# A change to a kernel

A Trainium2 kernel in Tile. Each change is traced through the code before it is run; then its result is given, and at the end why.

## The inputs

From the reference program:

~~~python
D_MODEL = 2048
BATCH = 1
SEQ = 256
DEPTH = 1
CHUNK = 64
Q_BLOCK = 128
SB_HEAD_DIM = 128
SB_WIDTH = D_MODEL // 4
SB_HEADS = SB_WIDTH // SB_HEAD_DIM
FOX_HEAD_DIM = 128
FOX_WIDTH = D_MODEL // 4
FOX_HEADS = FOX_WIDTH // FOX_HEAD_DIM
RWKV_HEAD_DIM = 64
RWKV_WIDTH = D_MODEL // 2
RWKV_HEADS = RWKV_WIDTH // RWKV_HEAD_DIM
DECAY_LORA = 64
AAA_LORA = 64
GATE_LORA = 160
RWKV_IN = 3 * RWKV_WIDTH + DECAY_LORA + AAA_LORA + GATE_LORA
N_BRANCHES = 3
N_IN = 3 * SB_WIDTH + 3 * FOX_WIDTH + FOX_HEADS + RWKV_IN + N_BRANCHES * D_MODEL
D_FF = 4 * D_MODEL
RMS_EPS = 1e-6
RWKV_GN_EPS = 64e-5
kernel_name = 'hybrid_sb_fox_rwkv7_block'
_drawn_inputs = setup_inputs
def setup_inputs(seed: int = 0) -> dict:
    key = jax.random.key(seed)
    ks = jax.random.split(key, 24)
    L, D = DEPTH, D_MODEL
    def nrm(k, shape, scale):
        return jax.random.normal(k, shape, jnp.float32) * scale
    return {
        'x': nrm(ks[0], (BATCH, SEQ, D), 1.0),
        'norm_mix_pre': 1.0 + nrm(ks[1], (L, D), 0.05),
        'norm_mix_post': 1.0 + nrm(ks[2], (L, D), 0.05),
        'norm_mlp_pre': 1.0 + nrm(ks[3], (L, D), 0.05),
        'norm_mlp_post': 1.0 + nrm(ks[4], (L, D), 0.05),
        'w_in': nrm(ks[5], (L, D, N_IN), D ** -0.5),
        'b_forget': 1.0 + nrm(ks[6], (L, FOX_HEADS), 0.5),
        'rwkv_mu': jax.random.uniform(ks[7], (L, RWKV_IN), jnp.float32),
        'rwkv_w0': nrm(ks[8], (L, RWKV_WIDTH), 0.5),
        'rwkv_w_up': nrm(ks[9], (L, DECAY_LORA, RWKV_WIDTH), 0.5 * DECAY_LORA ** -0.5),
        'rwkv_a0': nrm(ks[10], (L, RWKV_WIDTH), 0.1),
        'rwkv_a_up': nrm(ks[11], (L, AAA_LORA, RWKV_WIDTH), 0.5 * AAA_LORA ** -0.5),
        'rwkv_g_up': nrm(ks[12], (L, GATE_LORA, RWKV_WIDTH), GATE_LORA ** -0.5),
        'rwkv_k_k': 0.85 + nrm(ks[13], (L, RWKV_WIDTH), 0.05),
        'rwkv_k_a': 1.0 + nrm(ks[14], (L, RWKV_WIDTH), 0.05),
        'rwkv_r_k': nrm(ks[15], (L, RWKV_HEADS, RWKV_HEAD_DIM), 0.1),
        'rwkv_ln_w': 1.0 + nrm(ks[16], (L, RWKV_WIDTH), 0.05),
        'rwkv_ln_b': nrm(ks[17], (L, RWKV_WIDTH), 0.01),
        'w_branch_a': nrm(ks[18], (L, SB_WIDTH, D), SB_WIDTH ** -0.5),
        'w_branch_b': nrm(ks[19], (L, FOX_WIDTH, D), FOX_WIDTH ** -0.5),
        'w_branch_c': nrm(ks[20], (L, RWKV_WIDTH, D), RWKV_WIDTH ** -0.5),
        'w_out': nrm(ks[21], (L, D, D), D ** -0.5),
        'w_mlp_up': nrm(ks[22], (L, D, D_FF), D ** -0.5),
        'w_mlp_down': nrm(ks[23], (L, D_FF, D), D_FF ** -0.5),
    }
def setup_inputs(seed=0):
    import zlib
    import numpy as np
    out = dict(_drawn_inputs(seed))
    spreads = {}
    factors = {'rwkv_k_k': 52.361, 'rwkv_ln_w': 2.799, 'rwkv_ln_b': 25.048}
    for name, (base, spread) in spreads.items():
        noise = np.random.default_rng([zlib.crc32(name.encode()), seed]).standard_normal(out[name].shape)
        drawn = base * np.exp(spread * noise) if base else spread * noise
        out[name] = __import__('jax').numpy.asarray(drawn.astype(out[name].dtype))
    for name, factor in factors.items():
        out[name] = (out[name] * factor).astype(out[name].dtype)
    return out
~~~

## The kernel

This version passes the check below. Parts that the changes do not touch are left out, as marked.

~~~python
import math
from contextlib import ExitStack
import numpy as np
import concourse.bass as bass
import concourse.tile as tile
from concourse import mybir
from concourse._compat import with_exitstack
F32 = mybir.dt.float32
F32R = mybir.dt.float32r
AF = mybir.ActivationFunctionType
ALU = mybir.AluOpType
AX = mybir.AxisListType
PSUM = bass.MemoryType.PSUM
T = 256
D = 2048
KT = 16
AHEAD = 1
SHARE = 0.62
HALF = 1024
EPS = 1e-6
CE = -0.5 * math.exp(-0.5)
GN_EPS = 64e-5
ATT_SCALE = 128.0 ** -0.5
PC = {}
_c = 0
for _n, _w in (("g1", 16), ("g3", 16), ("mu", 27), ("w0", 8), ("a0", 8),
               ("ka", 8), ("kk", 8), ("rk", 8), ("lnw", 8), ("lnb", 8), ("bf", 1)):
    PC[_n] = _c
    _c += _w
NPAR = _c
MU_R, MU_K, MU_V, MU_X, MU_Y, MU_Z = 0, 8, 16, 24, 25, 26
CC = {}
_c = 0
for _n, _w in (("ident", 128), ("ones", 128), ("bones", 128), ("trig", 128), ("mst", 128),
               ("madd", 128), ("cen", 128), ("scm", 128), ("scan", 256)):
    CC[_n] = (_c, _w)
    _c += _w
NCON = _c
@with_exitstack
def hybrid_block(ctx, tc, xt, x, gains, params, consts, lora, gup, wst, out):
    nc = tc.nc
    V, A, G, PE = nc.vector, nc.scalar, nc.gpsimd, nc.tensor
    cpool = ctx.enter_context(tc.tile_pool(name="cpool", bufs=1))
    wpool = ctx.enter_context(tc.tile_pool(name="wpool", bufs=1))
    pkpool = ctx.enter_context(tc.tile_pool(name="pkpool", bufs=1))
    tpool = ctx.enter_context(tc.tile_pool(name="tpool", bufs=1))
    pg = ctx.enter_context(tc.tile_pool(name="pg", bufs=1, space=PSUM))
    pm = ctx.enter_context(tc.tile_pool(name="pm", bufs=1, space=PSUM))
    uid = [0]
    def nm(s):
        uid[0] += 1
        return f"{s}_{uid[0]}"
    def gps():
        return pg.tile([128, 512], F32, tag="gps", name=nm("gps"), bufs=4)
    def mps():
        return pm.tile([128, 512], F32, tag="mps", name=nm("mps"), bufs=4)
    def pk():
        return pkpool.tile([128, 512], F32R, tag="pk", name=nm("pk"), bufs=24)
    def tmp(n=T):
        return tpool.tile([128, T], F32, tag="tmp", name=nm("tmp"), bufs=3)
    ident = cpool.tile([128, 128], F32, name="ident")
    par = cpool.tile([128, NPAR], F32, name="par")
    def C(name, r=slice(0, 128), lo=0, hi=None):
        c0, w = CC[name]
        if name == "ident":
            return ident[r, lo:w if hi is None else hi]
        return con[r, c0 - 128 + lo:c0 - 128 + (w if hi is None else hi)]
    def P(name, i=0, r=slice(0, 128)):
        return par[r, PC[name] + i:PC[name] + i + 1]
    done = {}
    mix = [None]
    wait = [None]
    fin = [False]
    credit = [0.0]
    def step():
        if mix[0] is None or fin[0] or (wait[0] is not None and wait[0] not in done):
            return False
        wait[0] = None
        try:
            r = next(mix[0])
        except StopIteration:
            fin[0] = True
            return False
        if isinstance(r, tuple):
            if r[0] == "need":
                wait[0] = r[1]
                return True
            credit[0] -= r[1]
            return r[0] != "stage"
        credit[0] -= r
        return True
    def tick(f=1.0):
        credit[0] = min(credit[0] + f * SHARE, 1.5)
        while credit[0] > 0 and step():
            pass
    wpos = [0]
    wq = []
    side = []
    def wraw(n=None):
        raw = wpool.tile([128, HALF], F32, tag="raw", name=nm("raw"), bufs=3)
        nc.sync.dma_start(out=raw, in_=wst[wpos[0] if n is None else n])
        if n is None:
            wpos[0] += 1
        return raw
    def wsplit(raw):
        hi = wpool.tile([128, HALF], F32R, tag="whi", name=nm("whi"), bufs=3)
        lo = wpool.tile([128, HALF], F32R, tag="wlo", name=nm("wlo"), bufs=3)
        A.activation(hi, raw, AF.Copy)
        V.tensor_tensor(lo, raw, hi.bitcast(F32), ALU.subtract)
        wq.append((hi, lo))
    def wnext():
        while len(wq) < 1 + AHEAD and wpos[0] < wst.shape[0]:
            wsplit(wraw())
            if side:
                side.pop(0)()
        return wq.pop(0)
    def gemm(ps, hi, lo, pks, first, last, tick=lambda: None):
        n = len(pks)
        for i in range(n - 1 if last else n):
            PE.matmul(ps, hi[:, i * 128:i * 128 + 128], pks[i], start=first and i == 0, stop=False)
            if i == 5:
                tick()
        for i in range(n):
            PE.matmul(ps[:, 0:T], lo[:, i * 128:i * 128 + 128], pks[i][:, 0:T], start=False, stop=False)
        if last:
            PE.matmul(ps, hi[:, (n - 1) * 128:n * 128], pks[n - 1], start=False, stop=True)
        tick()
    def unit(pks):
        ps = gps()
        for h in range(2):
            hi, lo = wnext()
            gemm(ps, hi, lo, pks[8 * h:8 * h + 8], h == 0, h == 1, tick)
        return ps
    def tok(pks, lag=1):
        ps = [gps(), gps()]
        n = len(pks)
        kept = []
        def prod(hl, k0, tt):
            for w, parts in ((hl[0], (0, T)), (hl[1], (0,))):
                for k in (k0, k0 + 1):
                    for part in parts:
                        c = part + tt * 128
                        PE.matmul(ps[tt], pks[k][:, c:c + 128], w[:, (k - k0) * 512:(k - k0) * 512 + 512],
                                  start=k == 0 and part == 0 and w is hl[0], stop=w is hl[1] and k == n - 1)
        for k0 in range(0, n, 2):
            hl = wnext()
            if k0 >= n - 2 * lag:
                prod(hl, k0, 0)
                kept.append((hl, k0))
                tick()
                continue
            for w, parts in ((hl[0], (0, T)), (hl[1], (0,))):
                for k in (k0, k0 + 1):
                    for tt in range(2):
                        for part in parts:
                            c = part + tt * 128
                            PE.matmul(ps[tt], pks[k][:, c:c + 128], w[:, (k - k0) * 512:(k - k0) * 512 + 512],
                                      start=k == 0 and part == 0 and w is hl[0], stop=False)
                    if w is hl[1] or k == k0:
                        tick(0.7 if w is hl[0] else 0.5)
        yield ps[0]
        for hl, k0 in kept:
            prod(hl, k0, 1)
            tick()
        yield ps[1]
    def evac(ps, dst):
        b = tmp()
        A.activation(b, ps[:, T:2 * T], AF.Copy)
        V.tensor_tensor(dst, ps[:, 0:T], b, ALU.add)
    def split(src, dst, scale=None):
        if scale is None:
            A.activation(dst[:, 0:T], src, AF.Copy)
            V.tensor_tensor(dst[:, T:], src, dst[:, 0:T].bitcast(F32), ALU.subtract)
        else:
            A.activation(dst[:, 0:T], src, AF.Copy, scale=scale)
            V.scalar_tensor_tensor(dst[:, T:], src, scale, dst[:, 0:T].bitcast(F32), ALU.mult, ALU.subtract)
    def rsqrt(y, m, t):
        A.activation(t, m, AF.Ln)
        A.activation(y, t, AF.Exp, scale=-0.5)
        V.tensor_tensor(t, y, y, ALU.mult)
        V.tensor_tensor(t, t, m, ALU.mult)
        V.tensor_scalar(t, t, -0.5, 1.5, ALU.mult, ALU.add)
        V.tensor_tensor(y, y, t, ALU.mult)
    p1 = ExitStack()
    rp = p1.enter_context(tc.tile_pool(name="rp", bufs=1))
    con = rp.tile([128, NCON - 128], F32, name="con")
    def g1(w=T):
        return rp.tile([128, T], F32, tag="g1", name=nm("g1"), bufs=21)
    dum = cpool.tile([128, 1], F32, name="dum")
    G.memset(dum, 0.0)
    A.activation(dum, dum, AF.Tanh)
    X0 = rp.tile([128, KT, T], F32, tag="SC", name="x0", bufs=1)
    A6 = rp.tile([128, 6, T], F32, tag="b6", name="a6", bufs=1)
    nc.scalar.dma_start(out=par, in_=params)
    raws = {}
    for a, b, n in ((0, 2, 0), (2, 4, 2), (4, 8, 4), (8, 16, 1)):
        nc.scalar.dma_start(out=X0[:, a:b, :], in_=xt[:, a:b, :])
        raws[n] = wraw(n)
    side.append(lambda: nc.sync.dma_start(out=con, in_=consts[:, 128:]))
    side.append(lambda: nc.sync.dma_start(out=ident, in_=consts[:, 0:128]))
    cst = cpool.tile([128, 4], F32, name="cst")
    for i, v in enumerate((CE, GN_EPS, -0.5)):
        G.memset(cst[:, i:i + 1], v)
    omu = cpool.tile([128, 27], F32, name="omu")
    wah = cpool.tile([128, 24], F32, name="wah")
    oka = cpool.tile([128, 8], F32, name="oka")
# ... lines 207 to 210 left out
    def xsplit(k):
        if k < 8:
            u = rp.tile([128, 512], F32R, tag="BK", name=nm("xpk"), bufs=8)
        elif k < 13:
            u = rp.tile([128, 512], F32R, tag="AX", name=nm("xpk"), bufs=5)
        else:
            u = pk()
        split(X0[:, k, :], u, P("g1", k))
        xpk.append(u)
    def first(n):
        wsplit(raws.pop(n) if n in raws else wraw(n))
        return wq.pop()
    qb = [gps() for _ in range(3)]
    for h in range(2):
# ... lines 225 to 235 left out
        for j in w:
            for i in range(8):
                PE.matmul(qb[j][:, 0:T], w[j][1][:, i * 128:i * 128 + 128], xpk[8 * h + i][:, 0:T], start=False,
                          stop=h == 1 and i == 7)
    wpos[0] = 6
    rstd = rp.tile([128, T], F32, tag="cs", name="rstd1", bufs=1)
    def norm():
        for i in range(8):
            xf = X0[:, 2 * i:2 * i + 2, :]
            if i == 0:
                A.activation(A6[:, 0:2, :], xf, AF.Square)
            else:
                b = 2 + 2 * (i % 2)
                A.activation(A6[:, b:b + 2, :], xf, AF.Square)
# ... lines 250 to 257 left out
    def normed(k):
        t = tmp()
        V.scalar_tensor_tensor(t, X0[:, k, :], P("g1", k), rstd, ALU.mult, ALU.mult)
        split(t, upk[k])
    qk = []
    for h in range(8):
        ps = qb[h] if h < 3 else unit(xpk)
        qk.append(g1())
        evac(ps, qk[h])
        if h == 3:
            norm()
        for i in range(h + 1) if h == 3 else [h] if h > 3 else []:
            V.tensor_tensor(qk[i], qk[i], rstd, ALU.mult)
        if h >= 3:
            for k in range(2 * h - 6, 2 * h - 4):
                normed(k)
    side.extend(lambda k=k: normed(k) for k in range(10, KT))
    done["sbq"], done["sbk"] = qk[:4], qk[4:]
    def sb_mix():
        yield ("need", "sb")
        q, k, v = done["sbq"], done["sbk"], done["sbv"]
        B = rp.tile([128, 2, 4, 384], F32, tag="SC", name="sbt", bufs=1)
        z, t = B[:, 0], B[:, 1]
        m0 = rp.tile([128, 4, 384], F32, tag="b6", name="sbm", bufs=1)
        for h in range(4):
            ps = mps()
            PE.matmul(ps[:, 0:256], k[h][:, 0:128], q[h], start=True, stop=True)
            PE.matmul(ps[:, 256:384], k[h][:, 128:256], q[h][:, 128:256], start=True, stop=True)
            A.activation(z[:, h, :], ps[:, 0:384], AF.Copy, scale=ATT_SCALE)
            yield 0.1
        for hp in range(2):
            hs = slice(2 * hp, 2 * hp + 2)
            V.tensor_scalar(m0[:, hs], z[:, hs], 0.0, None, ALU.min)
            V.scalar_tensor_tensor(t[:, hs], m0[:, hs], 2.0, z[:, hs], ALU.mult, ALU.subtract)
            A.activation(t[:, hs], t[:, hs], AF.Exp)
            yield 1.4
        A.activation(t, t, AF.Ln, bias=1.0)
        for hp in range(2):
            hs = slice(2 * hp, 2 * hp + 2)
            V.tensor_tensor(t[:, hs], m0[:, hs], t[:, hs], ALU.subtract)
            V.tensor_tensor(z[:, hs], t[:, hs], z[:, hs], ALU.subtract)
            for h in (2 * hp, 2 * hp + 1):
                for c in (0, 256):
# ... lines 301 to 333 left out
    def fox_mix():
        yield ("need", "fox")
        q, k, v, f = done["foxq"], done["foxk"], done["foxv"], done["zz"]
        R = slice(32, 36)
        W = rp.tile([128, 16 * 256], F32, tag="SC", name="foxt", bufs=1)
        F6 = rp.tile([128, 6, T], F32, tag="b6", name="foxf", bufs=1)
# ... lines 340 to 344 left out
        V.tensor_scalar(m0, lf, 0.0, None, ALU.min)
        V.scalar_tensor_tensor(lf, m0, 2.0, lf, ALU.mult, ALU.subtract)
        A.activation(lf, lf, AF.Exp)
        A.activation(lf, lf, AF.Ln, bias=1.0)
        V.tensor_tensor(m0, m0, lf, ALU.subtract)
        G.memset(one, 1.0)
        V.tensor_tensor_scan(lf, one, m0, 0.0, ALU.mult, ALU.add)
        for _ in range(4):
            yield ("stage", 0.5)
        ps = mps()
        for tt in range(2):
            PE.matmul(ps[:, tt * 4:tt * 4 + 4], lf[:, tt * 128:tt * 128 + 128], C("ident", R, 32, 36),
                      start=True, stop=True)
        sm = cpool.tile([128, 40], F32, name="foxsm")
        ct, mx, nm_, su, ri = (sm[:, 8 * i:8 * i + 8] for i in range(5))
        V.tensor_copy(ct, ps[:, 0:8])
        for hp in range(2):
            ps = mps()
            for i in range(2):
                PE.matmul(ps[:, i * 256:i * 256 + 256],
                          C("ident", R, 32 + 2 * hp + i, 33 + 2 * hp + i).to_broadcast([4, 128]), lf,
                          start=True, stop=True)
            A.activation(cb[:, 2 * hp:2 * hp + 2, :], ps.rearrange("p (a b) -> p a b", a=2), AF.Copy)
        yield 0.2
        for h in range(4):
            ps = mps()
            PE.matmul(ps[:, 0:128], q[h][:, 0:128], k[h][:, 0:128], start=True, stop=True)
            PE.matmul(ps[:, 128:384], q[h][:, 128:256], k[h], start=True, stop=True)
            V.scalar_tensor_tensor(w[:, h, 0:128], ps[:, 0:128], ATT_SCALE, cb[:, h, 0:128], ALU.mult, ALU.subtract)
            V.scalar_tensor_tensor(w[:, h, 128:384], ps[:, 128:384], ATT_SCALE, cb[:, h, :], ALU.mult, ALU.subtract)
            V.scalar_tensor_tensor(w[:, h, 0:128], w[:, h, 0:128], ct[:, h:h + 1], C("madd"), ALU.add, ALU.add)
            V.tensor_scalar(w[:, h, 128:256], w[:, h, 128:256], ct[:, 4 + h:5 + h], None, ALU.add)
# ... lines 377 to 389 left out
        for h in range(4):
            V.tensor_scalar(w[:, h, 0:128], w[:, h, 0:128], ri[:, h:h + 1], None, ALU.mult)
            V.tensor_scalar(w[:, h, 128:384], w[:, h, 128:384], ri[:, 4 + h:5 + h], None, ALU.mult)
            yield ("stage" if h == 3 else "go", 0.4)
        for h in range(4):
            ps = mps()
            for i in range(3):
                PE.transpose(ps[:, i * 128:i * 128 + 128], w[:, h, i * 128:i * 128 + 128], C("ident"))
            A.activation(pT[:, h, :], ps[:, 0:384], AF.Copy)
            yield ("stage", 0.1)
        out = []
# ... lines 401 to 409 left out
    def shift(ps, i, dst, n=128):
        b, t = tmp(), tmp()
        zp = rp.tile([128, T + 1], F32, tag="zp", name=nm("zp"), bufs=2)
        G.memset(zp[:, 0:1], 0.0)
        A.activation(b[0:n], ps[0:n, T:2 * T], AF.Copy)
        V.tensor_tensor(t[0:n], ps[0:n, 0:T], b[0:n], ALU.add)
        A.activation(zp[0:n, 1:T + 1], t[0:n], AF.Copy, scale=P("mu", i, slice(0, n)))
        V.scalar_tensor_tensor(dst, t[0:n], omu[0:n, i:i + 1], zp[0:n, 0:T], ALU.mult, ALU.add)
    yc = [None] * 8
    def rwkv_lora():
        yield ("need", "lora")
        xl, sy, zz = done["zx"], done["zy"], done["zz"]
        A.activation(xl[0:64], xl[0:64], AF.Tanh)
        sz = zz[0:32]
        for s in (sy, sz):
            A.activation(s, s, AF.Tanh, scale=0.5)
            V.tensor_scalar(s, s, 0.5, 0.5, ALU.mult, ALU.add)
        done["xl"], done["sy"], done["sz"] = xl, sy, sz
        yield 1.5
    def rwkv_half(hf):
        PR = range(4 * hf, 4 * hf + 4)
        xl, sy, sz = done["xl"], done["sy"], done["sz"]
        kn, kx = {}, {}
        B6 = rp.tile([128, 6, T], F32, tag="b6", name=nm("b6"), bufs=1)
        rin = [B6[:, i, :] for i in range(4)]
        lor = {}
        def lora_load(p):
            if p in PR:
                lor[p] = rp.tile([128, 128], F32, tag="lor", name=nm("lor"), bufs=2)
                nc.scalar.dma_start(out=lor[p], in_=lora[:, p * 128:p * 128 + 128])
        lora_load(PR[0])
        for i2 in range(2):
# ... lines 442 to 454 left out
            sq = rp.tile([128, 2, T], F32, tag="AX", name=nm("sq"), bufs=5)
# ... lines 456 to 466 left out
        SC = rp.tile([128, 32, 128], F32, tag="SC", name=nm("SC"), bufs=1)
        At, Bt, Kt, Xt, bon = {}, {}, {}, {}, {}
        ecol = rp.tile([128, 4, 4], F32, tag="ecol", name=nm("ecol"), bufs=2)
        for i, p in enumerate(PR):
# ... lines 471 to 475 left out
            lw = rp.tile([128, T], F32, tag="lw", name=nm("lw"), bufs=1)
            c = rp.tile([128, T], F32, tag="cs", name=nm("cs"), bufs=1)
            th = rp.tile([128, T], F32, tag="tha", name=nm("tha"), bufs=1)
            em = rp.tile([128, T], F32, tag="em", name=nm("em"), bufs=1)
            ep = rp.tile([128, 4, 65], F32, tag="ep", name=nm("ep"), bufs=1)
# ... lines 481 to 493 left out
            kn[p] = rp.tile([128, T], F32, tag="kkr", name=nm("kkr"), bufs=1)
            V.scalar_tensor_tensor(kn[p], kx[p], P("kk", p), rin[i], ALU.mult, ALU.mult)
            V.scalar_tensor_tensor(th, th, 1.0, em, ALU.add, ALU.mult)
            At[p] = rp.tile([128, 4, 128], F32, tag="AX", name=nm("At"), bufs=5)
            Bt[p] = rp.tile([128, 4, 128], F32, tag="BK", name=nm("Bt"), bufs=8)
# ... lines 499 to 527 left out
            Kt[p] = rp.tile([128, 4, 128], F32, tag="BK", name=nm("Kt"), bufs=8)
            A.activation(Kt[p], psk.rearrange("p (c t) -> p c t", c=4), AF.Copy)
            bon[p] = g1()
            V.tensor_tensor(bon[p], psb[:, 0:T], v, ALU.mult)
            yield ("stage", 1.6)
        for i2 in range(2):
            for p in PR[2 * i2:2 * i2 + 2]:
# ... lines 535 to 539 left out
                Xt[p] = rp.tile([128, 4, 128], F32, tag="AX", name=nm("Xt"), bufs=5)
                A.activation(Xt[p][64:128], ps[64:128].rearrange("p (c t) -> p c t", c=4), AF.Copy)
            yield ("stage", 0.2)
        U = rp.tile([64, 32, 32], F32, tag="b6", name=nm("U"), bufs=1)
        Ti = rp.tile([64, 32, 32], F32, tag="Ti", name=nm("Ti"), bufs=1)
        tp = rp.tile([64, T], F32, tag="kkr", name=nm("tp"), bufs=1)
# ... lines 546 to 559 left out
        TW = rp.tile([64, 32, 32], F32, tag="b6", name=nm("TW"), bufs=1)
        V.transpose(out=TW[0:32].rearrange("t l i -> t i l"), in_=Ti[0:32].rearrange("l t i -> l i t"))
# ... lines 562 to 564 left out
        for _ in range(4):
# ... lines 566 to 570 left out
        for g in range(4):
            A.activation(TW[32:64, g:32:4, :], ps[32 * g:32 * g + 32, 0:256].rearrange("p (a b) -> p a b", a=8), AF.Copy)
        yield ("stage", 0.2)
        ps = mps()
# ... lines 575 to 577 left out
        for g in range(4):
            A.activation(SC[0:32, g:32:4, 32:64], ps[32 * g:32 * g + 32, 0:256].rearrange("p (a b) -> p a b", a=8),
                         AF.Copy)
        yield ("stage", 0.2)
        Pb = {}
        y = {}
        for p in PR:
            Pb[p] = rp.tile([128, 128], F32, tag="Pb", name=nm("Pb"), bufs=4)
            G.memset(Pb[p], 0.0)
            y[p] = g1()
        for c in range(4):
            sls = {p: [i * 8 + h * 4 + c for h in range(2)] for i, p in enumerate(PR)}
            rhs = {}
            HC = (slice(0, 64), slice(64, 128))
            for j in range(3):
                ps, os = PR[2 * j:2 * j + 2], PR[2 * j - 2:2 * j] if j else []
                psr = [mps(), mps()] if ps else None
                pso = mps() if os else None
                if c:
                    for i, p in enumerate(ps):
# ... lines 598 to 609 left out
                for hc in HC:
                    if ps:
                        if j not in rhs:
                            rhs[j] = rp.tile([64, 2, 128], F32, tag="rh", name=nm("rh"), bufs=2)
                        for i in range(2):
                            A.activation(rhs[j][:, i, hc], psr[i][hc, 0:64], AF.Copy)
                    for i, o in enumerate(os):
                        V.tensor_copy(Xt[o][0:64, c, hc], pso[hc, 64 * i:64 * i + 64])
                yield ("stage", 0.5)
            for j in range(2):
# ... lines 620 to 625 left out
                for i, p in enumerate(PR[2 * j:2 * j + 2]):
                    X = Xt[p]
# ... lines 628 to 633 left out
                for i, p in enumerate(PR[2 * j:2 * j + 2]):
                    n = 2 * j + i
                    if 0 < c < 3:
                        A.activation(Pb[p], Pb[p], AF.Copy, scale=ecol[:, n, c:c + 1])
                    for hr in HC:
                        if c == 0:
                            V.tensor_scalar(Pb[p][hr, hr], psp[hr, 64 * i:64 * i + 64], ecol[hr, n, c:c + 1], None,
                                            ALU.mult)
                        elif c < 3:
                            V.scalar_tensor_tensor(Pb[p][hr, hr], psp[hr, 64 * i:64 * i + 64], ecol[hr, n, c:c + 1],
                                                   Pb[p][hr, hr], ALU.mult, ALU.add)
                    A.activation(y[p][:, c * 64:c * 64 + 64], psy[i][:, 0:64], AF.Copy)
                yield ("stage", 1.2)
        gqs = {}
        def gup_load(p):
            if p in PR:
                gqs[p] = gq = rp.tile([128, 2, 128], F32, tag="gup", name=nm("gup"), bufs=2)
                nc.scalar.dma_start(out=gq[:, 0, :], in_=gup[0:128, 128 * p:128 * p + 128])
                nc.scalar.dma_start(out=gq[0:32, 1, :], in_=gup[128:160, 128 * p:128 * p + 128])
        gup_load(PR[0])
        for i2 in range(2):
            B6 = rp.tile([128, 6, T], F32, tag="b6", name=nm("gn"), bufs=1)
# ... lines 656 to 679 left out
    def mixers():
        yield from sb_mix()
        yield from fox_mix()
        yield from rwkv_lora()
        for hf in range(2):
            yield from rwkv_half(hf)
    mix[0] = mixers()
    def vtok():
        vs = []
        for ps in tok(upk):
            v = rp.tile([128, 512], F32, tag="BK", name=nm("vtok"), bufs=8)
            A.activation(v, ps, AF.Copy)
            vs.append(v)
        return vs
    for br in ("sb", "fox"):
# ... lines 695 to 705 left out
        if br == "sb":
            done["sb"] = True
            for i, (nme, n) in enumerate((("zx", 128), ("zy", 128), ("zz", 36))):
                ps = unit(upk)
                z = rp.tile([n, T], F32, name=nme)
                shift(ps, MU_X + i, z, n)
                done[nme] = z
            done["lora"] = True
        else:
            done["fox"] = True
    for hf in range(2):
        for s, mo in (("k", MU_K), ("r", MU_R), ("v", MU_V)):
            for p in range(4 * hf, 4 * hf + 4):
# ... lines 719 to 721 left out
                done[f"{s}{p}"] = d
    while "yb" not in done:
        assert step() or not fin[0]
    ya, yb = done["ya"], done["yb"]
    def gate():
        ths = []
        for ps in tok(upk):
            th = rp.tile([128, 512], F32, tag="th", name=nm("th"), bufs=3)
            A.activation(th, ps, AF.Tanh, scale=0.5)
            ths.append(th)
        return ths
    def branch(ys, ths, m, first):
        for tt, ps in enumerate(tok(ys)):
            th = ths[tt]
            if first:
                V.scalar_tensor_tensor(m[:, tt, :], th, 1.0, ps, ALU.add, ALU.mult)
            else:
                V.scalar_tensor_tensor(th, th, 1.0, ps, ALU.add, ALU.mult)
                V.tensor_tensor(m[:, tt, :], m[:, tt, :], th, ALU.add)
    ms = []
    for g in range(4):
        m = rp.tile([128, 2, 512], F32, tag="m", name=nm("m"), bufs=4)
        branch(ya, gate(), m, True)
        branch(yb, gate(), m, False)
        ms.append(m)
    while not fin[0]:
        step()
    ycp = []
    for p in range(8):
        y = pk()
        split(yc[p], y)
        ycp.append(y)
    mpk = []
    for g in range(4):
        thc = gate()
        branch(ycp, thc, ms[g], False)
        for j in range(4):
            ps = mps()
            for tt in range(2):
                PE.transpose(ps[:, tt * 128:tt * 128 + 128], ms[g][:, tt, j * 128:j * 128 + 128], C("ident"))
            u = pk()
            split(ps[:, 0:T], u, 0.5)
            mpk.append(u)
    p1.close()
    p2 = ctx.enter_context(tc.tile_pool(name="p2", bufs=1))
    def fm():
        return p2.tile([128, 7, 128], F32R, tag="fm", name=nm("fm"), bufs=16)
    def gain(n, tiles):
        t = [a.bitcast(F32) for a in tiles]
        return t, [lambda g=g: nc.sync.dma_start(out=t[g], in_=gains[n:n + 1, 512 * g:512 * g + 512]
                                                 .to_broadcast([128, 512])) for g in range(4)]
    def rstd_of(ss, eps, sums):
        if sums is None:
            sums = cpool.tile([128, 1], F32, name=nm("ssum"))
            V.tensor_reduce(sums, ss[:, 0:3], AX.X, ALU.add)
            V.tensor_scalar(sums, sums, 1.0 / D, eps, ALU.mult, ALU.add)
            return sums
        r = cpool.tile([128, 1], F32, name=nm("rs"))
        G.tensor_scalar(r, ss[:, 3:4], 1.0 / D, sums, ALU.mult, ALU.add)
        G.tensor_tensor(r, r, cst[:, 2:3], ALU.pow)
        return r
    g2, loads = gain(0, [fm().rearrange("p a b -> p (a b)")[:, 0:512] for _ in range(4)])
    x1 = [p2.tile([128, D], F32, tag="x1", name=nm("x1"), bufs=2) for _ in range(2)]
    for c in range(0, D, 512):
        for tt in range(2):
            loads.append(lambda tt=tt, c=c: nc.sync.dma_start(out=x1[tt][:, c:c + 512],
                                                              in_=x[tt * 128:tt * 128 + 128, c:c + 512]))
    side.extend(loads)
    mg = [p2.tile([128, D], F32, tag="y", name=nm("mg"), bufs=2) for _ in range(2)]
    def junk():
        return p2.tile([128, 512], F32, tag="junk", name=nm("junk"), bufs=2)
    def add_mixed(tt, c, w):
        V.scalar_tensor_tensor(x1[tt][:, c:c + w], mg[tt][:, c:c + w], r2[tt], x1[tt][:, c:c + w], ALU.mult, ALU.add)
    r2, sum2 = [], []
    ss2 = cpool.tile([128, 2, 4], F32, name="ss2")
    for g in range(4):
        gs = slice(512 * g, 512 * g + 512)
        for tt, ps in enumerate(tok(mpk, 4 if g == 3 else 1)):
            def gained():
                V.tensor_tensor(mg[tt][:, gs], ps, g2[g], ALU.mult)
            A.activation(junk(), ps, AF.Square, accum_out=ss2[:, tt, g:g + 1])
            if g < 3:
                gained()
                if g == 2:
                    sum2.append(rstd_of(ss2[:, tt, :], EPS, None))
                continue
            r2.append(rstd_of(ss2[:, tt, :], EPS, sum2[tt]))
            if tt == 0:
                gained()
                for c in range(0, D, 512):
                    add_mixed(0, c, 512)
            else:
                pend = gained
    upk2 = []
    ss3 = cpool.tile([128, 2, 4], F32, name="ss3")
    trs = []
    def turned(k2, tt):
        for i in range(2):
            PE.transpose(trs[k2 // 2][:, i * T + tt * 128:i * T + tt * 128 + 128],
                         x1[tt][:, (k2 + i) * 128:(k2 + i) * 128 + 128], C("ident"))
    for k2 in range(0, KT, 2):
        while len(trs) < min(k2 // 2 + 4, 8):
            trs.append(mps())
            turned(2 * len(trs) - 2, 0)
        if k2 == 8:
            pend()
        add_mixed(1, 128 * k2, 256)
        turned(k2, 1)
        for i in range(2):
            u = pk()
            split(trs[k2 // 2][:, i * T:i * T + T], u, P("g3", k2 + i))
            upk2.append(u)
    AF_ = {1: 0, 2: 1, 4: 2, 7: 3, 5: 4, 6: 5, 3: 6}
    work, posts, hl = [], [], {}
    def drive():
        while work:
            prep, run = work.pop(0)
            if prep is None:
                run(None)
                continue
            for w in [(prep, run)] + [w for w in work if w[0]][:AHEAD]:
                if w not in hl:
                    hl[w] = w[0]()
            now, posts[:] = posts[:], []
            run(hl.pop((prep, run)))
            for f in now:
                f()
        while posts:
            posts.pop(0)()
    base = wst.shape[0] - 256
    def braw(q, c0, d, n):
        i, j = int(n[0]) - 1, int(n[1]) - 1
        u = base + 64 * q + 32 + 8 * (c0 // 512 + j) + 2 * d
        raw = p2.tile([128, HALF], F32, tag="raw2", name=nm("raw"), bufs=6)
        nc.sync.dma_start(out=raw.rearrange("p (r c) -> p r c", r=2),
                          in_=wst[u:u + 2, :, 512 * i:512 * i + 512].rearrange("r p c -> p r c"))
        return raw
    def parts(raw):
        wsplit(raw)
        return wq.pop()
    assert len(wq) == wpos[0] - base == AHEAD
    eps4, sum4 = [], []
    ss4 = cpool.tile([128, 2, 4], F32, name="ss4")
    ys = []
    hid, fmh, fml = {}, {}, {}
    def up(q, j):
        ps = [None]
        def run(hl, half):
            if half == 0:
                ps[0] = gps()
            gemm(ps[0], hl[0], hl[1], upk2[8 * half:8 * half + 8], half == 0, half == 1)
            if half:
                posts.append(post)
        def post():
            b, t = tmp(), tmp()
            A.activation(b, ps[0][:, T:2 * T], AF.Copy)
            V.tensor_tensor(t, ps[0][:, 0:T], b, ALU.add)
            A.activation(t, t, AF.Relu)
            if j % 2 == 0:
                hid[q, j // 2] = pk().bitcast(F32).rearrange("p (s t) -> p s t", s=4)
            h = hid[q, j // 2]
            A.activation(h[:, 0:4:3] if j % 2 == 0 else h[:, 1:3], t.rearrange("p (s t) -> p s t", s=2), AF.Square)
            if q == 0 and j < 8:
                A.activation(junk(), x1[j % 2][:, 512 * (j // 2):512 * (j // 2) + 512], AF.Square,
                             accum_out=ss3[:, j % 2, j // 2:j // 2 + 1])
            if q == 0 and j in (8, 9):
                e = cpool.tile([128, 2], F32, name=nm("eps4"))
                V.tensor_reduce(e[:, 0:1], ss3[:, j % 2, :], AX.X, ALU.add)
                V.tensor_scalar(e[:, 0:1], e[:, 0:1], 1.0 / D, EPS, ALU.mult, ALU.add)
                V.tensor_tensor(e[:, 1:2], e[:, 0:1], e[:, 0:1], ALU.mult)
                V.tensor_scalar(e[:, 1:2], e[:, 1:2], EPS, None, ALU.mult)
                eps4.append(e[:, 1:2])
        return [(lambda half=half: wq.pop(0) if wq else parts(wraw(base + 64 * q + 2 * j + half)), lambda hl, half=half: run(hl, half)) for half in range(2)]
    def forms(q, m):
        h = hid.pop((q, m))
        s = p2.tile([128, 4, 128], F32, tag="sfm", name=nm("sfm"), bufs=1)
        V.tensor_tensor(s[:, 0:2], h[:, 0:4:2], h[:, 3:4].to_broadcast([128, 2, 128]), ALU.subtract)
        V.tensor_tensor(s[:, 2], h[:, 0], s[:, 1], ALU.add)
        V.tensor_tensor(s[:, 3], s[:, 2], h[:, 1], ALU.subtract)
        hi, lo = fm(), fm()
        A.activation(hi[:, 0:3], h[:, 0:3], AF.Copy)
        A.activation(hi[:, 3:7], s, AF.Copy)
        V.tensor_tensor(lo[:, 0:3], h[:, 0:3], hi[:, 0:3].bitcast(F32), ALU.subtract)
        V.tensor_tensor(lo[:, 3:7], s, hi[:, 3:7].bitcast(F32), ALU.subtract)
        fmh[m], fml[m] = hi, lo
    def down(q, sb):
        Q, R, vx = {}, {}, {}
        c0 = 1024 * sb
        y11, y12 = ys[0][:, c0:c0 + 512], ys[0][:, c0 + 512:c0 + 1024]
        y21, y22 = ys[1][:, c0:c0 + 512], ys[1][:, c0 + 512:c0 + 1024]
        def add(a, b):
            V.tensor_tensor(R[a], R[a], R[b], ALU.add)
        def dma_add(a, b):
            G.dma_start(out=R[a], in_=R[b], accum_op=ALU.add)
        def prep(f, d):
            if f == 3:
                R["22"], R["12"] = braw(q, c0, d, "22"), braw(q, c0, d, "12")
                r = parts(R["22"])
                add("22", "12")
            elif f == 7:
                R["11"] = braw(q, c0, d, "11")
                r = parts(R["22"])
                add("22", "11")
                dma_add("12", "11")
            elif f == 1:
                r = parts(R["11"])
            elif f == 6:
                R["21"] = braw(q, c0, d, "21")
                r = parts(R["22"])
                dma_add("22", "21")
            elif f == 2:
                r = parts(R["21"])
            elif f == 5:
                r = parts(R["12"])
            else:
                r = parts(R["22"])
            return r
        def run(f, d, hl):
            if d == 0:
                Q[f] = gps() if f in (3, 7, 1) else mps()
            for i in range(2):
                a, b = fmh[2 * d + i][:, AF_[f], :], fml[2 * d + i][:, AF_[f], :]
                w, wl = (x[:, 512 * i:512 * i + 512] for x in hl)
                PE.matmul(Q[f], a, w, start=d == 0 and i == 0, stop=False)
                PE.matmul(Q[f], b, w, start=False, stop=False)
                PE.matmul(Q[f], a, wl, start=False, stop=d == 3 and i == 1)
            if d == 3:
                posts.append(lambda: post(f))
        def acc(y, p, op=ALU.add):
            V.tensor_tensor(y, y, p, op)
        def first(y, p, op=ALU.add):
            if q == 0:
                A.activation(y, p, AF.Copy, scale=1.0 if op == ALU.add else -1.0)
            else:
                acc(y, p, op)
        def post(f):
            if f == 3:
                first(y12, Q[3], ALU.subtract)
            elif f == 1:
                first(y11, Q[1])
            elif f == 6:
                v = vx["v"] = junk()
                A.activation(v, Q[6], AF.Copy)
                acc(v, Q[1], ALU.subtract)
                acc(y12, v)
                acc(v, Q[7], ALU.subtract)
                first(y22, v)
            elif f == 2:
                acc(y11, Q[2])
            elif f == 5:
                acc(y12, Q[5], ALU.subtract)
                acc(y22, Q[5], ALU.subtract)
            elif f == 4:
                first(y21, Q[4])
                acc(y21, vx["v"], ALU.subtract)
        def item(f, d):
            return (lambda: prep(f, d), lambda hl: run(f, d, hl))
        return [{f: item(f, d) for f in range(1, 8)} for d in range(4)]
    for j in range(KT):
        work.extend(up(0, j))
        if j % 2:
            work.append((None, lambda _, m=j // 2: posts.append(lambda: forms(0, m))))
    drive()
    ys.extend(p2.tile([128, D], F32, tag="y", name=nm("y"), bufs=2) for _ in range(2))
    hp = {}
    def split3(m):
        h = hid.pop((3, m))
        for i in range(2):
            t = fm().rearrange("p a b -> p (a b)")[:, 0:512]
            src = h[:, 0:4:3] if i == 0 else h[:, 1:3]
            hi = t[:, 0:T].rearrange("p (s t) -> p s t", s=2)
            A.activation(hi, src, AF.Copy)
            V.tensor_tensor(t[:, T:].rearrange("p (s t) -> p s t", s=2), src, hi.bitcast(F32), ALU.subtract)
            hp[2 * m + i] = t
    def later(f):
        return (None, lambda _: posts.append(f))
    def first3():
        wpos[0] = base + 3 * 64 + 32
        for _ in range(1 + AHEAD):
            wsplit(wraw())
    old = []
    for q in range(3):
        for sb in range(2):
            for d, F in enumerate(down(q, sb)):
                ua, ub = (up(q + 1, 8 * sb + 2 * d + j) for j in range(2))
                fs = [old.pop(0) if old else None for _ in range(2)]
                for it in (F[3], ua[0], fs[0], F[7], F[1], ua[1], F[6], F[2], ub[0], fs[1], F[5], ub[1], F[4]):
                    if it:
                        work.append(it)
                if sb:
                    for m in (2 * d, 2 * d + 1):
                        old.append(later(lambda q=q, m=m: forms(q + 1, m) if q < 2 else split3(m)))
    work.append((None, lambda _: first3()))
    work.extend(old)
    drive()
    hp = [hp[k] for k in range(KT)]
    g4, loads = gain(1, [pk() for _ in range(4)])
    side.extend(loads)
    for g in range(4):
        gs = slice(512 * g, 512 * g + 512)
        for tt, ps in enumerate(tok(hp, 3 if g == 3 else 1)):
            yv = ys[tt][:, gs]
            V.tensor_tensor(yv, yv, ps, ALU.add)
            A.activation(junk(), yv, AF.Square, accum_out=ss4[:, tt, g:g + 1])
            def gained():
                V.tensor_tensor(yv, yv, g4[g], ALU.mult)
            if g < 3:
                gained()
                if g == 2:
                    sum4.append(rstd_of(ss4[:, tt, :], eps4[tt], None))
            else:
                r4 = rstd_of(ss4[:, tt, :], None, sum4[tt])
                gained()
                for c in range(0, D, 512):
                    cs = slice(c, c + 512)
                    V.scalar_tensor_tensor(x1[tt][:, cs], ys[tt][:, cs], r4, x1[tt][:, cs], ALU.mult, ALU.add)
                    nc.sync.dma_start(out=out[tt * 128:tt * 128 + 128, cs], in_=x1[tt][:, cs])
def _cols(w, c0, n=128):
    b = w[:, c0:c0 + n]
    k = b.shape[0] // 128
    b = b.reshape(k, 128, n).transpose(1, 0, 2).reshape(128, k * n)
    return [b[:, i:i + HALF] for i in range(0, k * n, HALF)]
def _stream(w_in, wa, wb, wc, wo, wu, wd):
    o = []
    def tcols(w, c0):
        for r in range(0, w.shape[0], 256):
            o.extend(_cols(w[r:r + 256], c0, 512))
    def cols(w, c0):
        o.extend(_cols(w, c0))
    for base in (0, 1536):
        for s in (0, 512):
            for h in range(4):
                cols(w_in, base + s + 128 * h)
        tcols(w_in, base + 1024)
        if base == 0:
            cols(w_in, 6148)
            cols(w_in, 6276)
            z = np.zeros((D, 128), w_in.dtype)
            z[:, 0:32] = w_in[:, 6404:6436]
            z[:, 32:36] = w_in[:, 3072:3076]
            cols(z, 0)
    for hf in range(2):
        for c0 in (4100, 3076, 5124):
            for p in range(4 * hf, 4 * hf + 4):
                cols(w_in, c0 + 128 * p)
    for g in range(0, D, 512):
        tcols(w_in, 6436 + g)
        tcols(wa, g)
        tcols(w_in, 8484 + g)
        tcols(wb, g)
    for g in range(0, D, 512):
        tcols(w_in, 10532 + g)
        tcols(wc, g)
    for g in range(0, D, 512):
        tcols(wo, g)
    for q in range(4):
        for j in range(KT):
            cols(wu, (q * KT + j) * 128)
        for g in range(0, D, 512):
            tcols(wd[q * D:(q + 1) * D], g)
    return np.stack(o)
def _consts():
    i = np.arange(128)
    same = (i[:, None] // 64 == i[None, :] // 64)
    c = {
        "ident": np.eye(128),
        "ones": np.ones((128, 128)),
        "bones": same,
        "trig": i[:, None] > i[None, :],
        "mst": i[:, None] < i[None, :],
        "madd": np.where(i[None, :] <= i[:, None], 0.0, -1e30),
        "cen": np.eye(128) - same / 64.0,
        "scm": np.where(i[None, :] < 64, (i[:, None] % 64) < (i[None, :] % 64),
                        (i[:, None] % 64) <= (i[None, :] % 64)),
        "scan": np.broadcast_to((np.arange(256) % 64 != 0)[None, :], (128, 256)),
    }
    return np.concatenate([np.asarray(c[n], np.float32) for n in CC], 1)
def _params(d):
    def col(v):
        return np.ascontiguousarray(v.reshape(-1, 128).T)
# ... lines 1102 to 1128 left out
def kernel(**inputs):
# ... lines 1130 to 1133 left out
    for name, a in _arrays(inputs).items():
        a = np.ascontiguousarray(a)
        arrays[f"in_{name}_dram"] = a
        args.append(nc.dram_tensor(f"in_{name}_dram", a.shape, mybir.dt.from_np(a.dtype),
                                   kind="ExternalInput").ap())
    args.append(nc.dram_tensor("out_0_dram", (T, D), F32, kind="ExternalOutput").ap())
# ... lines 1140 to 1145 left out
~~~

## The check

Each version is built for the chip and then run in the instruction-level simulator with its race detector on. The run must end, and the outputs must be finite and agree with the reference within bounds. A version can fail by a data race, a semaphore race, a deadlock, NaN or inf, wrong values, a read of memory that it has not written, or a refusal by the build. The simulator fills memory that was never written with NaN and refuses most reads of bytes that still belong to an earlier tile. Tile gives a tile its slot at its first write; tiles of one tag take their slots in the order in which the code first writes them, while other ready work may be reordered; a deadlock over slots is found when the kernel is built.

## Change 1, to the kernel above

~~~diff
--- before.py
+++ after.py
@@ -40,6 +40,7 @@
 def hybrid_block(ctx, tc, xt, x, gains, params, consts, lora, gup, wst, out):
     nc = tc.nc
     V, A, G, PE = nc.vector, nc.scalar, nc.gpsimd, nc.tensor
+    ctx.enter_context(tc.manual_schedule(engines={mybir.EngineType.PE}))
     cpool = ctx.enter_context(tc.tile_pool(name="cpool", bufs=1))
     wpool = ctx.enter_context(tc.tile_pool(name="wpool", bufs=1))
     pkpool = ctx.enter_context(tc.tile_pool(name="pkpool", bufs=1))
~~~

### Trace

1. One hunk, one line: `tc.manual_schedule(engines={mybir.EngineType.PE})` is entered before the first pool and stays open to the end of `hybrid_block`. By its name and argument it takes TensorE out of Tile's reordering, so PE issues in the order the code writes. No buffer, tag, shape, index or operand changes. It bears on every tag whose release needs a PE instruction: `gps` (4 banks), `mps` (4 banks), `whi`/`wlo` (3), `pk` (24), `fm` (16), `BK` (8). The Trainium skill does not say what this call does with semaphores; the line names a schedule and removes no dependency.

2. Can data dependencies form a cycle? Every read or write depends on an earlier-traced access. The side mixers run through `step()` inside `tick()`, so their matmuls are traced between the gemm matmuls, after `yield ("need", ...)` is met. Code order for PE satisfies all these edges. A cycle needs a first write whose slot is freed only by a PE instruction written later. The next steps count those.

3. `whi`/`wlo`, bufs=3. `wnext` fills `wq` to `1 + AHEAD` = 2, then pops. When pair n is popped, pair n+1 is split and pair n-1's matmuls are already written: two live. In `tok` with lag=1 the kept pair is the last one, consumed before the next `wnext`: still at most three.

4. `tok(mpk, 4 if g == 3 else 1)`, n=16, lag=4: pairs k0 = 8, 10, 12, 14 are kept, four pairs against three slots. Number the pairs of this call W0..W7, slot = index mod 3 from some offset. At k0=8, W4 is popped and W5 split. At k0=10, W6 is split and needs W3's slot; W3 was fully consumed at k0=6. At k0=12, W7 is split and needs W4's slot. W4's last readers are `prod(hl, k0, 1)`, written after `yield ps[0]`. `prod(W7, 14, 0)` is written before them.

5. Follow step 4 with PE in code order. PE sequence: prod(W4,tt0), prod(W5,tt0), prod(W6,tt0), prod(W7,tt0), then prod(W4,tt1). prod(W7,tt0) reads `hi` of W7, written by `A.activation(hi, raw, AF.Copy)`. That write needs a free `whi` slot. The three slots hold W4, W5, W6, and each is released only after its tt1 product, which stands behind prod(W7,tt0) on PE. This is a cycle: PE waits on ScalarE, ScalarE waits on a slot, the slot waits on PE.

6. Count check against the passing constants: how does bufs=3 serve four kept pairs there? With PE free to reorder, prod(W4,tt1) is ready once W4 is split: it accumulates into `ps[1]`, whose earlier matmuls (k0 ≤ 6) are done. The scheduler can issue it ahead of prod(W7,tt0), which frees W4's slot. The changed line takes away that move. Re-check of the kept test: `k0 >= n - 2 * lag` = 16 − 8 = 8, so 8, 10, 12, 14 are kept; `range(0, 16, 2)` ends at 14. Both tags carry `bufs=3` in `wsplit`. The count holds: 4 > 3.

7. Earlier places. `gps`: `gate()` takes two banks and evacuates both into `th`; `branch` takes two more; four slots, each released by ScalarE or VectorE reads of finished groups. `th` bufs=3 holds two. In the opening, `qb` holds three banks and lines 225 to 235, which load `w[j]` pairs, are left out, as are parts of `sb_mix`, `fox_mix`, `norm` and `rwkv_half`; an earlier cycle there cannot be judged.

8. Later places, briefly. `trs`: at k2=0 four `mps` tiles are taken; at k2=2 the fifth needs slot 0, whose `split` readers were written at k2=0, so it closes. The final `tok(hp, 3)` keeps k0 = 10, 12, 14: three pairs, with `wpos[0] < wst.shape[0]` stopping further splits, so it fits in three slots. In step 4's call the lookahead pair W8 waits for a slot too, but its readers come later.

9. PSUM flags. In `prod`, `start` is set only at k=0, part 0, on `hl[0]`; `ps[0]` and `ps[1]` are separate tiles in separate banks. The Trainium skill's PSUM page says matmuls start and complete in program order, so code order keeps each group's first matmul first. No value changes.

10. Weighing. The slot cycle of steps 4 and 5 follows from printed lines and holds on every schedule once PE is fixed to code order; slot deadlocks are found at build, ahead of any simulated race. A loss of PE semaphores is not shown by any line. The forecast is a deadlock on `whi`/`wlo` at g == 3 of the `mpk` projection.

Verdict before the run: it deadlocks (chance of passing: 10 in 100).

### Result

The version deadlocked.

~~~text
DeadlockException: Deadlock detected!
Tile pk_1268_6472 (needed by I-6473, InstActivation from kernel.py::176) is waiting for a slot of tag 'pk' of pool 'pkpool' (bufs=24); all of that tag's slots are held by pk_1217_6217, pk_1218_6220, pk_1219_6223, pk_1220_6226, pk_1221_6229, pk_1222_6232, pk_1223_6235, pk_1224_6238, pk_38_285, pk_39_286, pk_40_287, pk_41_288, pk_42_289, pk_43_290, pk_44_291, pk_45_292, pk_46_293, pk_47_294, pk_48_295, pk_49_296, pk_50_297, pk_51_298, pk_52_299, pk_53_300.
Tile mps_1317_6721 (needed by I-6722, InstMatmult from kernel.py::762) is waiting for a slot of tag 'mps' of pool 'pm' (bufs=4); all of that tag's slots are held by mps_1267_6469, mps_1269_6475, mps_1271_6481, mps_1273_6487.
Tile whi_1334_6785 (needed by I-6787, InstActivation from kernel.py::109) is waiting for a slot of tag 'whi' of pool 'wpool' (bufs=3); all of that tag's slots are held by whi_1315_6701, whi_1328_6749, whi_1331_6767.
Tile raw_1342_6837 (needed by I-6838, InstDMACopy from kernel.py::102) is waiting for a slot of tag 'raw' of pool 'wpool' (bufs=3); all of that tag's slots are held by raw_1333_6783, raw_1336_6801, raw_1339_6819.
If the tiles on a line above must be live at the same time, raise bufs= for their tag or give some of them another tag.
  line 1141, in kernel: with tile.TileContext(nc) as tc:
~~~

## Trying a fix

The trace's steps 4 and 5 name a later fault; the message shows an earlier one. `pk_1268` is the first `mpk` tile. The 24 `pk` slots hold the eight `ycp` tiles (`pk_1217` to `pk_1224`) and the sixteen `upk` tiles (`pk_38` to `pk_53`), all read until g=3's `gate` and `branch`. So group 0's splits wait, and its transposes keep all four `mps` slots (`mps_1267` to `mps_1273`). Group 1's first transpose, into `mps_1317`, then stalls PE, now in code order by the `manual_schedule` line, ahead of the g=2 and g=3 products that would free `pk`. `whi_1334` and `raw_1342` queue behind. The repair must write every gate and branch before any transpose; more `pk` would cost space. The `whi`/`wlo` cycle needs lag 3 instead of 4.

~~~diff
--- before.py
+++ after.py
@@ -757,4 +757,5 @@
         thc = gate()
         branch(ycp, thc, ms[g], False)
+    for g in range(4):
         for j in range(4):
             ps = mps()
@@ -798,5 +799,5 @@
     for g in range(4):
         gs = slice(512 * g, 512 * g + 512)
-        for tt, ps in enumerate(tok(mpk, 4 if g == 3 else 1)):
+        for tt, ps in enumerate(tok(mpk, 3 if g == 3 else 1)):
             def gained():
                 V.tensor_tensor(mg[tt][:, gs], ps, g2[g], ALU.mult)
~~~

All `upk` and `ycp` reads now precede the sixteen `mpk` writes on PE, so 24 slots come free; the four `ms` tiles already have four `m` slots. With lag 3, W5 to W7 fill three weight slots, and the lookahead W8 waits only for products written before its readers. No space is added. Later `gps`, `mps`, `fm` and `pk` counts close in code order; the main risk is an unseen effect of `manual_schedule`. Chance of passing: 83 in 100.

The patched version passed the check.

The run confirms that the patched order builds and passes with PE still in code order; it was not run on a chip. The patch cures the fault. It gives up one kept pair of weights. The fault asks for less than "every gate and branch before any transpose": by the count, group 0's transposes could have stayed where they were, since they fit the four `mps` slots and PE stalls only at the fifth `mps` tile. The `mpk` writes are splits on ScalarE and VectorE, not on PE; what PE now issues after the `upk` and `ycp` reads is the transposes that feed them. The lag hunk was not tested alone, so its need rests on the count. "the sixteen `upk` tiles" is an inference: the allocation is left out.

## Why change 1 failed

The rule that decides comes from the check's description and the code: a first write needs a free slot of its tag, and a slot is freed only after its holder's last access, here its last reader. Once PE keeps code order, such readers may not stand behind a PE instruction that waits on that write for all of the tag's slots at once.

The same lines stand in the passing kernel. There Tile could move the later gate and branch matmuls ahead of the blocked transposes. That freedom, not the slot counts, protected them.

On a chip. The build stops while the instructions are being ordered, so no program exists and nothing reaches a chip.

The trace in hindsight. Step 2 set the right test, but `pk`, listed in step 1, was never counted, and step 7 passed over the `mpk` loop.

Step 10 is false in "a deadlock on `whi`/`wlo` at g == 3 of the `mpk` projection": the build stops earlier, over `pk` and `mps`.

Steps 4 to 6 recount correctly, four kept pairs against three slots, but no run shows that cycle by itself: the failing build stops before it, and the patched version has lag 3. Step 1 read the call's meaning from its name, which the result supports. Its list of "every tag" is incomplete: PE also reads `g1` tiles as `q` and `k` in `sb_mix`, `AX` tiles as `xpk`, and `m` tiles in the transposes of `ms[g]`. Step 7's doubt about an earlier slot cycle in left-out lines is closed, since the patched version passes with those lines unchanged.

To carry over. When a change fixes one engine to code order, count live tiles against `bufs` for every tag that engine reads or writes, from the top of the kernel. At each first write into a full tag, check whether the holders' last readers stand, on that engine, behind an instruction that this write blocks, directly or through the slots of another tag.
